# A change to a kernel

A Trainium2 kernel in Tile. Each change is traced through the code before it is run; then its result is given, and at the end why.

## The inputs

From the reference program:

~~~python
D_MODEL = 1024
BATCH = 1
SEQ = 1024
DEPTH = 1
CTX_LEN = 256
GRID_W = 64
A_CHUNK = 2 * GRID_W
A_WIDTH = D_MODEL
A_GROUPS = 8
A_GROUP_DIM = A_WIDTH // A_GROUPS
GLA_HEADS = 4
GLA_DK = D_MODEL // 2
GLA_DV = D_MODEL
GLA_HEAD_K = GLA_DK // GLA_HEADS
GLA_HEAD_V = GLA_DV // GLA_HEADS
GLA_GATE_RANK = 16
GLA_TAU = 16.0
GLA_CHUNK = 64
N_EXPERTS = 16
N_EXPERT_GROUPS = 4
EXPERTS_PER_GROUP = N_EXPERTS // N_EXPERT_GROUPS
TOP_K = 2
D_EXPERT = 3 * D_MODEL // 2
MOE_BLOCK = 128
EPS = 1e-6
IN_SIZES = (2 * A_WIDTH, GLA_DK, GLA_DK, GLA_DV, GLA_DV, GLA_GATE_RANK, GLA_GATE_RANK, 2 * D_MODEL)
IN_COLS = sum(IN_SIZES)
kernel_name = "hybrid_gmlp_gla_moe_diffusion_block"
_drawn_inputs = setup_inputs
def setup_inputs(seed: int = 0) -> dict:
    key = jax.random.key(seed)
    ks = iter(jax.random.split(key, 32))
    nrm = lambda shape, std: jax.random.normal(next(ks), shape, jnp.float32) * std
    L = DEPTH
    return {
        "x": nrm((BATCH, SEQ, D_MODEL), 1.0),
        "c": nrm((BATCH, D_MODEL), 1.0),
        "ctx": nrm((BATCH, CTX_LEN, D_MODEL), 1.0),
        "c_ctx": nrm((D_MODEL,), 1.0),
        "w_mod": nrm((L, D_MODEL, 6 * D_MODEL), 0.5 * D_MODEL ** -0.5),
        "b_mod": nrm((L, 6 * D_MODEL), 0.01),
        "g_norm1": 1.0 + nrm((L, D_MODEL), 0.01),
        "g_norm2": 1.0 + nrm((L, D_MODEL), 0.01),
        "w_in": nrm((L, D_MODEL, IN_COLS), D_MODEL ** -0.5),
        "w_gate2": nrm((L, 2, GLA_GATE_RANK, GLA_DK), GLA_GATE_RANK ** -0.5),
        "b_gate2": nrm((L, 2, GLA_DK), 0.1),
        "gla_norm_g": 1.0 + nrm((L, GLA_DV), 0.01),
        "sgu_ln_g": 1.0 + nrm((L, A_WIDTH), 0.01),
        "sgu_ln_b": nrm((L, A_WIDTH), 0.01),
        "sgu_w": nrm((L, A_GROUPS, A_CHUNK, A_CHUNK), A_CHUNK ** -0.5),
        "sgu_b": 1.0 + nrm((L, A_GROUPS, A_CHUNK), 0.01),
        "w_branch_a": nrm((L, A_WIDTH, D_MODEL), A_WIDTH ** -0.5),
        "w_branch_b": nrm((L, GLA_DV, D_MODEL), GLA_DV ** -0.5),
        "b_branch": nrm((L, 2 * D_MODEL), 0.01),
        "w_out": nrm((L, D_MODEL, D_MODEL), D_MODEL ** -0.5),
        "w_router": nrm((D_MODEL, N_EXPERTS), D_MODEL ** -0.5),
        "b_router": nrm((N_EXPERTS,), 0.01),
        "w_exp_gate": nrm((L, N_EXPERTS, D_MODEL, D_EXPERT), D_MODEL ** -0.5),
        "w_exp_up": nrm((L, N_EXPERTS, D_MODEL, D_EXPERT), D_MODEL ** -0.5),
        "w_exp_down": nrm((L, N_EXPERTS, D_EXPERT, D_MODEL), D_EXPERT ** -0.5),
        "g_final": 1.0 + nrm((D_MODEL,), 0.01),
    }
def setup_inputs(seed=0):
    import zlib
    import numpy as np
    out = dict(_drawn_inputs(seed))
    spreads = {}
    factors = {'ctx': 3.81,
     'c_ctx': 5.384,
     'g_norm1': 5.775,
     'g_norm2': 18.203,
     'b_gate2': 4.632,
     'gla_norm_g': 99.708,
     'sgu_ln_g': 94.17,
     'sgu_ln_b': 92.332,
     'sgu_b': 64.0,
     'b_branch': 28.855,
     'b_router': 33.769,
     'g_final': 168.021}
    for name, (base, spread) in spreads.items():
        noise = np.random.default_rng([zlib.crc32(name.encode()), seed]).standard_normal(out[name].shape)
        drawn = base * np.exp(spread * noise) if base else spread * noise
        out[name] = __import__('jax').numpy.asarray(drawn.astype(out[name].dtype))
    for name, factor in factors.items():
        out[name] = (out[name] * factor).astype(out[name].dtype)
    return out
~~~

## The kernel

This version passes the check below. Parts that the changes do not touch are left out, as marked.

~~~python
import numpy as np
import concourse.bacc as bacc
import concourse.bass as bass
import concourse.tile as tile
from concourse import bass_utils, mybir
F32 = mybir.dt.float32
F32R = mybir.dt.float32r
BF16 = mybir.dt.bfloat16
I32 = mybir.dt.int32
U32 = mybir.dt.uint32
AF = mybir.ActivationFunctionType
ALU = mybir.AluOpType
# ... lines 13 to 16 left out
S = 1024
D = 1024
CT = 256
E = 16
# ... lines 21 to 31 left out
FIRST = "x1 i w0 x2 q0 w1 w2 q1 w3 w4 w5 w6 w7".split()
STEPS = """N1 C10 M0 C11 C12 P0 C13 N2 W36 L3 C20 C21 S0 Q0 M1 C22 C23 P1 G00 Q1 M2 G01 P2 Q2 M3 G02 P3 S1 Q3 M4 G03 P4 G10 G11 Q4 M5 G12 P5 G13 F Q5 M6
G04 G14 P6 L4 Q6 M7 G05 P7 G15 N3 Q7 D3 G06 G16 G07 G17 N4"""
ROWS = False
GA, SIDE = 1, (2, 2, 2, 2, 2, 2, 2, 2)
VORD = [2, 3, 4, 5, 0, 1, 6, 7, 8, 9]
AHEAD = 10
PC = [(0, 1, 2), (3,), (4,), (5, 6, 7)]
XAP = True
# ... lines 41 to 47 stand in the diff
C_C, C_CC, C_G1, C_BB, C_BM, C_GLA, C_LNG = 0, 8, 16, 24, 40, 56, 64
N_COLS = 72
W_CHUNKS = ([("v", 3072 + 264 * i, 264) for i in range(4)]
            + [("k", 2560 + 256 * i, 256) for i in range(2)]
            + [("q", 2048 + 256 * i, 256) for i in range(2)]
            + [("r", 4096 + 256 * i, 256) for i in range(4)]
            + [("gb", 6176 + 256 * i, 256) for i in range(4)]
# ... lines 55 to 64 left out
def constants():
# ... lines 66 to 74 left out
    i = np.concatenate([
        (s % 64) <= t64, (s % 64) >= t64,
        2 * (s + 128 * (np.arange(16) // 2)[None, :]) + (np.arange(16) % 2)[None, :],
        np.broadcast_to(2 * (S + np.arange(CAP) % TRASH)[:, None], (CAP, 16)).reshape(128, 144),
# ... lines 79 to 87 left out
    sl = np.zeros((128, 4, 16), np.float32)
    sl[:, 0] = RANK
    sl[:, 1] = 128 + 32 * np.array(UNITS)
    sl[:, 2] = 16.0 ** ((e - 1) % 5)
    sl[:, 3] = 15 - e + 65536 * (e == 0)
    c = np.arange(128)[None, :]
    z = np.concatenate([
        np.broadcast_to(16 * c, (128, 128)), 32 + 0 * s, 1 + 0 * s, -(S + s), S + s,
# ... lines 96 to 98 left out
    return f, i, g.reshape(128, 96), ((s - t) % 32 == 0).astype(np.float32), z, sl.reshape(128, 64)
# ... lines 100 to 103 left out
def lay_out(x, c, ctx, c_ctx, w_mod, b_mod, g_norm1, g_norm2, w_in, w_gate2, b_gate2, gla_norm_g, sgu_ln_g,
# ... lines 105 to 117 left out
    A["g2"] = np.repeat(f(np.asarray(g_norm2)[0].reshape(2, 4, 128)), 32, 1)
# ... lines 119 to 135 left out
    wgu = np.stack([w.reshape(E, 4, 2, 128, 3, 4, 128) for w in (wg, wu)], 6)
    A["w_gu"] = np.ascontiguousarray(wgu.transpose(0, 4, 1, 3, 2, 5, 6, 7).reshape(E, 12, 128, 2048))
    A["w_d"] = np.ascontiguousarray(wd.reshape(E, 6, 2, 128, D).transpose(0, 1, 3, 2, 4).reshape(E, 6, 128, 2048))
    A["kf"], A["ki"], A["kg"], A["k32"], A["kz"], A["ks"] = constants()
    return A
def body(tc, A, out):
    nc = tc.nc
    V, SC, PE, GP, SP = nc.vector, nc.scalar, nc.tensor, nc.gpsimd, nc.sync
    dr = tc.alloc_tile_pool(name="dr", bufs=1, space=DRAM)
    def scratch(shape, name, dt=F32):
        return dr.tile(list(shape), dt, name=name)
    kT_d = scratch((128, 4, S), "kT_d")
    qT_d = scratch((128, 4, S), "qT_d")
    v_d = scratch((S, 2, D), "v_d", F32R)
    vh_d = scratch((S, D), "vh_d")
    u_d = scratch((128, 8, S), "u_d")
    ma_d = scratch((128, 8, S), "ma_d")
    ga_d = scratch((128, 8, S), "ga_d")
    r_d = scratch((S, D), "r_d")
    gbl_d = scratch((128, 8, S), "gbl_d")
    o_d = scratch((S, D), "o_d")
# ... lines 157 to 159 left out
    x1_d = scratch((S + TRASH, D), "x1_d")
    h2_d = scratch((S + TRASH, 4 * QW), "h2_d")
    cp = tc.alloc_tile_pool(name="cp", bufs=1)
    ps = tc.alloc_tile_pool(name="ps", bufs=1, space=PSUM)
# ... lines 164 to 166 left out
    def ax(name="ax"):
        return ps.tile([128, 512], F32, name=name, tag="ax", bufs=AXB)
    kf = cp.tile([128, 384], F32, name="kf")
    ident, ones, rankm = (kf[:, 128 * i:128 * i + 128] for i in range(3))
    cols = cp.tile([128, N_COLS], F32, name="cols")
    SP.dma_start(cols, A["cols"])
    mods = cp.tile([128, 2, 16], F32, name="mods")
# ... lines 174 to 180 stand in the diff
    def rstd(dst, ssum, n, scale, pool):
        m = pool.tile([128, n], F32, name="rs_m", bufs=3)
        V.tensor_scalar(m, ssum, scale, EPS, op0=ALU.mult, op1=ALU.add)
        y = pool.tile([128, n], F32, name="rs_y", bufs=3)
        t = pool.tile([128, n], F32, name="rs_t", bufs=3)
        V.tensor_scalar(t.bitcast(I32), m.bitcast(I32), 1, None, op0=ALU.logical_shift_right)
        V.tensor_scalar(y.bitcast(I32), t.bitcast(I32), -1, 0x5F3759DF, op0=ALU.mult, op1=ALU.add)
        for i in range(3):
            V.tensor_mul(t, y, y)
            V.scalar_tensor_tensor(t, t, -0.5, m, op0=ALU.mult, op1=ALU.mult)
            V.scalar_tensor_tensor(dst if i == 2 else y, t, 1.5, y, op0=ALU.add, op1=ALU.mult)
    hp = tc.alloc_tile_pool(name="hp", bufs=1)
    WMAX = 8 * 264
    off = {}
    o0 = 0
    for ch in W_CHUNKS:
        off.setdefault(ch[0], []).append((o0, ch[2]))
        o0 += 8 * ch[2]
    def split(raw, n, k, hi_pool, tag="w"):
        wh = hi_pool.tile([128, WMAX], F32R, name="wh", tag="wh", bufs=2)
        wl = hi_pool.tile([128, WMAX], F32R, name="wl", tag="wl", bufs=2)
        SC.activation(wh[:, :n], raw[:, :n], AF.Copy)
        V.tensor_sub(wl[:, :n], raw[:, :n], wh[:, :n].bitcast(F32))
        w = n // k
        return (wh[:, :n].rearrange("p (k n) -> p k n", k=k), wl[:, :n].rearrange("p (k n) -> p k n", k=k))
# ... lines 206 to 212 left out
    def gemm(acc, Wst, Wmv, kk):
        n, tot = 0, 3 * kk
        for k in range(kk):
            for a, b in ((0, 0), (0, 1), (1, 0)):
                end = PE.matmul(acc, Wst[a](k), Wmv[b](k), start=n == 0, stop=n == tot - 1)
                n += 1
        return end
# ... lines 220 to 222 left out
    gp = tc.alloc_tile_pool(name="gp", bufs=1)
    lrT = gp.tile([98, CT + S], F32R, name="lrT")
    cx = tc.alloc_tile_pool(name="cx", bufs=1)
    ctx_kT = cx.tile([128, 4, CT], F32, name="ctx_kT")
    ctx_v = cx.tile([128, 2, 2, D], F32R, name="ctx_v")
    xp = tc.alloc_tile_pool(name="xp", bufs=1)
    wp = tc.alloc_tile_pool(name="wp", bufs=2, side="right", reuse_waits="tile")
    x0 = tc.alloc_tile_pool(name="x0", bufs=1, side="right")
    H = (lambda t0, tn: tuple(lambda k, a=a: a[:, k, t0 % 512:t0 % 512 + tn] for a in hx[t0 // 512]))
    HC = (lambda t0, tn: (lambda k: hch[:, k, t0:t0 + tn], lambda k: hcl[:, k, t0:t0 + tn]))
    W_ = (lambda w, c0, cn: (lambda k: w[0][:, k, c0:c0 + cn], lambda k: w[1][:, k, c0:c0 + cn]))
    def value_tile(j, w, i):
# ... lines 235 to 237 left out
        end = gemm(p[:, :264], src(t0, 128), W_(w, 0, 264), 8)
# ... lines 239 to 242 left out
        if i >= 2:
            GP.dma_start(v_d[t0:t0 + 128, :, cs], s)
        if j == 3:
            lr = tv.tile([128, 3, 32], F32, name="lr", bufs=4)
            V.tensor_copy(lr, p[:, None, 232:264].to_broadcast([128, 3, 32]))
            lrs.append((lr, i))
            if len(lrs) > 2:
                with tc.issue_after(end.ins):
                    low_rank(*lrs.pop(0))
    lrs = []
    def low_rank(lr, i):
        pt = ax()
        PE.transpose(pt[0:96, 0:128], lr.rearrange("p a b -> p (a b)"), ident)
        ts = slice(128 * i, 128 * i + 128)
        SC.activation(lrT[0:96, ts], pt[0:96, 0:128], AF.Copy)
        V.tensor_sub(lrT[32:64, ts], pt[32:64, 0:128], lrT[32:64, ts].bitcast(F32))
    silp = x0.tile([128, 8, 32], F32, name="silp")
    GP.memset(silp, 0.0)
    SC.activation(sil.rearrange("p k j -> p j k"), cols[:, 0:16].rearrange("p (j k) -> p j k", j=2), AF.Silu)
    GP.tensor_copy(silp[:, :, 0:2], sil)
# ... lines 263 to 269 left out
    def normed_rows(m):
        st = x0.tile([128, 2, 2], F32, name="st", bufs=2)
        for j in range(2):
            sq = x0.tile([128, D], BF16, name="sq", bufs=1)
            SC.activation(sq, xs_[m][j], AF.Square, accum_out=st[:, 0, j:j + 1])
        rstd(st[:, 1, :], st[:, 0, :], 2, 1.0 / D, x0)
        for j in range(2):
            if m in SCS:
                SC.activation(xs_[m][j], xs_[m][j], AF.Copy, scale=st[:, 1, j:j + 1])
            else:
                V.tensor_scalar(xs_[m][j], xs_[m][j], st[:, 1, j:j + 1], None, op0=ALU.mult)
    def turned(m, k0):
        xt = xs_[m]
        p = mm("xnt")
        for k in range(2):
            for j in range(2):
                c = 128 * (k0 + k)
                PE.transpose(p[:, 256 * k + 128 * j:256 * k + 128 * j + 128], xt[j][:, c:c + 128], ident)
        return p.rearrange("p (k t) -> p k t", k=2)
    def modulate(m):
        s = int(m == 0)
        hi, lo = (hch, hcl) if m == 0 else (a[:, :, 256 * (1 - m % 2):256 * (2 - m % 2)] for a in hx[(m - 1) // 2])
        for k0 in range(0, 8, 2):
            p = turned(m, k0)
            t = x0.tile([128, 2, 256], F32, name="t", bufs=2)
            for k in range(2):
                c = k0 + k
                if k in MODS:
                    SC.activation(t[:, k], p[:, k], AF.Identity, scale=mods[:, s, 8 + c:9 + c], bias=mods[:, s, c:c + 1])
                else:
                    V.tensor_scalar(t[:, k], p[:, k], mods[:, s, 8 + c:9 + c], mods[:, s, c:c + 1], op0=ALU.mult,
                                    op1=ALU.add)
            SC.activation(hi[:, k0:k0 + 2], t, AF.Copy)
            V.tensor_sub(lo[:, k0:k0 + 2], t, hi[:, k0:k0 + 2].bitcast(F32))
# ... lines 304 to 316 left out
    def mod_block(c):
# ... lines 318 to 321 left out
        for k in range(8):
            q = 32 * (k % 4)
            PE.matmul(p[q:q + 32, 0:256], silp[:, k, :], w[:, k, :], start=k < 4, stop=k >= 4, tile_position=(0, q))
# ... lines 325 to 327 left out
    def mod_cols(c):
        row, p = mrow[c], mm("modt")
        for u in range(2):
            PE.matmul(p[:, 2 * u:2 * u + 2], row[:, 128 * u:128 * u + 128], pick, start=True, stop=True)
# ... lines 332 to 335 left out
        V.tensor_scalar(mods[:, :, 8 + c], mods[:, :, 8 + c], 1.0, cols[:, C_G1 + c:C_G1 + c + 1], op0=ALU.add,
                        op1=ALU.mult)
# ... lines 338 to 353 left out
    GP.memset(junk, 0.0)
    def warm(n):
        p = ps.tile([128, 512], F32, name="warm", tag="gt", bufs=1)
        for _ in range(n):
            PE.matmul(p[:, 0:256], junk[:, 0:128], junk, start=True, stop=True)
# ... lines 359 to 364 left out
    def copied(m, k0):
        dst = raw[k0 // 4][:, k0 % 4:k0 % 4 + 2, 256 * m - 256:256 * m]
        if k0 % 4:
            SC.activation(dst, turned(m, k0), AF.Copy)
        else:
            V.tensor_copy(dst, turned(m, k0))
    def q_mod(c):
        r = raw[c // 4][:, c % 4]
        hi, lo = (a[:, c] for a in hx[0])
        V.tensor_scalar(r, r, mods[:, 0, 8 + c:9 + c], mods[:, 0, c:c + 1], op0=ALU.mult, op1=ALU.add)
        SC.activation(hi, r, AF.Copy)
        V.tensor_sub(lo, r, hi.bitcast(F32))
    def q_split(j):
        r = wraws[j]
        wh, wl = (wp.tile([128, WMAX], F32R, name=t, tag=t, bufs=2) for t in ("wh", "wl"))
        for h in range(2):
            hs = slice(1024 * h, 1024 * h + 1024)
            SC.activation(wh[:, hs], r[:, hs], AF.Copy)
            V.tensor_sub(wl[:, hs], r[:, hs], wh[:, hs].bitcast(F32))
        wq_[j] = tuple(a[:, 0:2048].rearrange("p (k n) -> p k n", k=8) for a in (wh, wl))
    def q_part(j, c):
        hi, lo = (a[:, c] for a in hx[0])
        for i in range(2):
            wh, wl = (w[:, c, 128 * i:128 * i + 128] for w in wq_[j])
            for n, (a, b) in enumerate(((wh, hi), (wl, hi), (wh, lo))):
                PE.matmul(accs[2 * j + i], a, b, start=c + n == 0, stop=(c, n) == (7, 2))
    def q_out(p, cc, t0):
        s = x0.tile([128, 512], F32, name="ks", bufs=2)
        SC.activation(s, p, AF.Copy, scale=128.0 ** -0.5)
# ... lines 394 to 436 left out
    tv = tc.alloc_tile_pool(name="tv", bufs=1, reuse_waits="tile")
    t1 = tc.alloc_tile_pool(name="t1", bufs=1, reuse_waits="tile")
    def mod_chunk(n):
        acc = t1.tile([128, 512], F32, name="macc", bufs=2)
# ... lines 441 to 522 left out
    sp = tc.alloc_tile_pool(name="sp", bufs=1, side="right", reuse_waits="tile")
# ... lines 524 to 549 left out
        SC.activation(l, l, AF.Exp, scale=-1.0)
        SC.activation(l, l, AF.Ln, bias=1.0)
        V.scalar_tensor_tensor(l, p, 0.0, l, op0=ALU.min, op1=ALU.subtract)
        r = l if d == 0 else l[:, ::-1]
        V.tensor_tensor_scan(r, starts, r, 0.0, op0=ALU.mult, op1=ALU.add)
        return la
    def gla_block(d, t0, kT, v, qT, pool, at=None, mk=None):
        f = d
        sec = 1 - f
        last = 63 if d == 0 else 0
# ... lines 560 to 581 left out
        if qT is not None:
# ... lines 583 to 587 left out
            pa = ax("att")
# ... lines 589 to 619 left out
    t1 = tc.alloc_tile_pool(name="t1", bufs=1, reuse_waits="tile")
# ... lines 621 to 623 left out
    side, ends = [], []
# ... lines 625 to 658 left out
    t1 = tc.alloc_tile_pool(name="t1", bufs=1, reuse_waits="tile")
    mk = sp.tile([128, 2, 64], I32, name="mk")
    SP.dma_start(mk.rearrange("p a b -> p (a b)"), A["ki"][:, 0:128])
    at = [sp.tile([128, 4, 128], F32, name=f"at{d}") for d in range(2)]
# ... lines 663 to 676 left out
    for i in range(8):
        for d in range(2):
# ... lines 679 to 701 left out
            ss = t1.tile([128, 8], F32, name="ss", bufs=2)
# ... lines 703 to 725 left out
    ps = tc.alloc_tile_pool(name="ps1", bufs=1, space=PSUM, reuse_waits="tile")
    MMB, AXB = 5, 3
    t1 = tc.alloc_tile_pool(name="t1", bufs=1, reuse_waits="tile")
# ... lines 729 to 747 left out
    zp = tc.alloc_tile_pool(name="zp", bufs=1, side="right", reuse_waits="tile")
    t2 = tc.alloc_tile_pool(name="t2", bufs=1, side="right", reuse_waits="tile")
# ... lines 750 to 797 left out
    t3 = tc.alloc_tile_pool(name="t3", bufs=1, reuse_waits="tile")
# ... lines 799 to 807 left out
    for j in range(4):
        w = wload(A["w_a"][j], 2048, 8)
        for cc in range(2):
            c = 2 * j + cc
            for t0 in (0, 512):
# ... lines 813 to 815 left out
                g0 = t3.tile([128, 512], F32, name="g0", bufs=2)
# ... lines 817 to 821 left out
    mt1, mt0 = (tc.alloc_tile_pool(name=f"mt{i}", bufs=1, side="right", reuse_waits="tile") for i in (1, 0))
    mT = [[mt.tile([128, 4, 8, 128], F32R, name=f"m{x}") for x in range(2)] for mt in (mt0, mt1)]
    GB = (lambda j: (lambda k: gbh[j][:, k, :], lambda k: gbl[j][:, k, :]))
    for j in range(4):
        w = wload(A["w_b"][j], 2048, 8)
        for cc in range(2):
            c = 2 * j + cc
            for th in range(2):
# ... lines 830 to 832 left out
                g0 = t3.tile([128, 512], F32, name="g0", bufs=2)
# ... lines 834 to 850 left out
    t1 = tc.alloc_tile_pool(name="t1", bufs=1, reuse_waits="tile")
    wo = []
    for j in range(4):
# ... lines 854 to 857 left out
        else:
            wh = t1.tile([128, 8, 256], F32R, name=f"woh{j}")
            wl = t1.tile([128, 8, 256], F32R, name=f"wol{j}")
# ... lines 861 to 886 left out
    def out_gemm(i, p, pieces):
        for n in pieces:
            q, k0 = n // 2, 4 * (n % 2)
# ... lines 890 to 894 left out
    def fetch(i):
        xt = t1.tile([128, D], F32, name="xt", bufs=2)
        SP.dma_start(xt, A["x"][128 * i:128 * i + 128])
        x1 = t1.tile([128, D], F32, name="x1", bufs=2)
        xa = t1.tile([128, D], F32, name="xa", bufs=1)
        h2 = t1.tile([128, 4, QW], F32, name="h2", bufs=2)
        ss = t1.tile([128, 4], F32, name="ss", bufs=2)
        R = t1.tile([128, 9, 16], F32, name="R", bufs=3)
        T = t1.tile([128, 24], F32, name="T", bufs=3)
        st_[i] = xt, x1, xa, h2, ss, R, T
    def residual(i, h, p):
        xt, x1, xa, h2, ss, _, _ = st_[i]
        hs = slice(512 * h, 512 * h + 512)
        V.tensor_mul(x1[:, hs], p, gt1[:, hs])
        end = V.tensor_add(x1[:, hs], x1[:, hs], xt[:, hs])
        SC.activation(h2[:, 2 * h:2 * h + 2, 0:256], x1[:, hs].rearrange("p (a b) -> p a b", a=2), AF.Square,
                      accum_out=ss[:, h:h + 1])
# ... lines 912 to 915 left out
    def turned_rows(i, h, hT):
        x1 = st_[i][1]
# ... lines 918 to 921 left out
    def second_rstd(i):
        ss = st_[i][4]
        V.tensor_add(ss[:, 2:3], ss[:, 0:1], ss[:, 1:2])
        rstd(ss[:, 3:4], ss[:, 2:3], 1, 1.0 / D, t1)
    def second_norm(i, last=False):
        xt, x1, xa, h2, ss, _, _ = st_[i]
        for h in range(2):
            if last:
                hs = slice(512 * h, 512 * h + 512)
                scaled = SC.activation(xa[:, hs], xa[:, hs], AF.Copy, scale=ss[:, 3:4])
                end = GP.tensor_add(h2[:, 2 * h:2 * h + 2, 0:256], xa[:, hs].rearrange("p (a b) -> p a b", a=2),
# ... lines 933 to 938 left out
    def logits(hT, last=False):
# ... lines 940 to 953 left out
    def choose(i, p):
        _, _, _, h2, ss, R, T = st_[i]
# ... lines 956 to 958 left out
        SC.activation(pr, L, AF.Exp, bias=T[:, 0:1])
# ... lines 960 to 969 left out
    def choose_in_group(i):
        _, _, _, h2, ss, R, T = st_[i]
# ... lines 972 to 987 left out
    def finish(i):
# ... lines 989 to 991 left out
        GP.memset(h2[:, :, 258:QW], 0.0)
        V.tensor_scalar(h2[:, :, 256:258], T[:, None, 8:10].to_broadcast([128, 4, 2]), T[:, 6:7], None, op0=ALU.mult)
        SC.dma_start(h2_d[128 * i:128 * i + 128], h2.rearrange("p h c -> p (h c)"))
    def place(i):
        _, _, _, _, _, R, T = st_[i]
        t16 = R[:, 5, :]
        p = ax("pos")
        PE.matmul(p[:, 0:16], ones, cum, start=True, stop=False)
        PE.matmul(p[:, 0:16], rankm, t16, start=False, stop=True)
        ts = R[:, 7, :]
        oh1, oh2, t16, u16 = (R[:, q, :] for q in range(3, 7))
        V.scalar_tensor_tensor(ts, p[:, 0:16], 16.0, kg[:, 0, :], op0=ALU.mult, op1=ALU.add)
        own_row(i)
        V.tensor_add(cum, cum, t16)
        for j, oh in ((0, oh1), (1, oh2)):
            V.scalar_tensor_tensor(u16, oh, 1.0, ts, op0=ALU.mult, op1=ALU.mult, accum_out=T[:, 20 + j:21 + j])
        tix[i] = cp.tile([128, 2], I32, name="tix", bufs=2)
        placed.append(V.tensor_copy(tix[i], T[:, 20:22]))
    def own_row(i):
        R = st_[i][5]
        V.tensor_scalar(own[:, i, :], kz[:, 0:128], R[:, 7, 0:1], R[:, 5, 0:1], op0=ALU.is_equal, op1=ALU.mult)
        V.tensor_copy(tri[:, i, 3:4], R[:, 4, 0:1])
    def own_rows():
        p = ax("own")
        for i in range(8):
            PE.matmul(p[:, 0:4], own[:, i, :], tri[:, i, :], start=i == 0, stop=i == 7)
        f = t1.tile([128, 4], F32, name="f3")
# ... lines 1019 to 1023 left out
        placed.append(V.tensor_copy(tk0, f[:, 0:1]))
        V.tensor_copy(ch0, f[:, 3:4])
    def scatter(i):
        for j in range(2):
            st = GP.indirect_dma_start(out=tab, out_offset=bass.IndirectOffsetOnAxis(ap=tix[i][:, j:j + 1], axis=0),
                                       in_=tok[:, 2 * i + j:2 * i + j + 1], in_offset=None)
            for o in scat:
                tc.declare_no_dep(st.ins, o.ins, reason="each entry of the table is written once")
            scat.append(st)
    order = [(e, n, i) for e in range(E) for n, k in (("w_gu", 12), ("w_d", 6)) for i in range(k)]
    pages = []
    used = [0, 0]
    def page_tile(shape):
        n = used[0] % 10
        used[0] += 1
        if n < 2:
            return wp.tile(shape, F32, name="praw", tag="wraw", bufs=2)
        if n < 6:
            return wq.tile(shape, F32, name="raw", bufs=4)
        return wp.tile(shape, F32, name="praw", tag=("wh", "wl")[n % 2], bufs=2)
# ... lines 1044 to 1047 left out
    def load():
        e, n, i = order.pop(0)
        raw = page_tile([128, 2048])
        pages.append([raw, None])
# ... lines 1052 to 1064 left out
    def page():
        raw_pages(1)
        hl = part(0)
        pages.pop(0)
        return tuple(hl[:, j, :].rearrange("p (k n) -> p k n", k=2) for j in range(2))
    for i in range(8):
# ... lines 1071 to 1073 left out
        if i == 4:
            mt0.release()
            wq = tc.alloc_tile_pool(name="wq", bufs=1, side="right", reuse_waits="tile")
# ... lines 1077 to 1094 left out
        end = residual(i, 1, p[1])
# ... lines 1096 to 1110 left out
    with tc.issue_after(end.ins):
# ... lines 1112 to 1118 left out
    with tc.issue_after(nt.ins):
# ... lines 1120 to 1123 left out
    PE.matmul(p[:, 0:16], ones, cum, start=True, stop=True)
    with tc.issue_after(placed[-1].ins):
# ... lines 1126 to 1128 left out
    ep_ = tc.alloc_tile_pool(name="ep", bufs=1, reuse_waits="tile")
    ps = tc.alloc_tile_pool(name="ps2", bufs=1, space=PSUM, reuse_waits="tile")
    def pt(name, tag, bufs):
        return ps.tile([128, 512], F32, name=name, tag=tag, bufs=bufs)
    h2_quarter = h2_d.rearrange("t (g c) -> (t g) c", g=4)
    def gather(dst, src, idx):
        return GP.indirect_dma_start(out=dst, out_offset=None, in_=src,
# ... lines 1136 to 1144 left out
    with tc.issue_after(counted.ins), tc.issue_after(scaled.ins):
# ... lines 1146 to 1150 left out
    with tc.issue_after(first_xa[1].ins):
# ... lines 1152 to 1161 left out
    tkA, chA, tkB, chB = tks[:, 0], chs[:, 0], tks[:, 1:3], chs[:, 1:3]
# ... lines 1163 to 1165 left out
    def places():
        X = mybir.AxisListType.X
        sq = [128, 16, 16]
        key = ep_.tile([128, 16], F32, name="key")
        V.scalar_tensor_tensor(key, cf, 16.0, ks[:, 3], op0=ALU.mult, op1=ALU.add)
        w = ep_.tile(sq, F32, name="w16")
        V.tensor_tensor(w, key[:, None, :].to_broadcast(sq), key[:, :, None].to_broadcast(sq), op=ALU.is_gt)
        rank = ep_.tile([128, 16], F32, name="rank")
        V.tensor_reduce(rank, w, axis=X, op=ALU.add)
        sel = ep_.tile(sq, F32, name="sel", tag="sel")
        V.tensor_tensor(sel, ks[:, 0, :, None].to_broadcast(sq), rank[:, None, :].to_broadcast(sq), op=ALU.is_equal)
        f = ep_.tile([128, 5, 16], F32, name="fi")
        V.tensor_copy(f[:, 0:3], ids)
        V.tensor_scalar(f[:, 3], ks[:, 3], -1.0, 15.0, op0=ALU.mult, op1=ALU.add)
# ... lines 1180 to 1182 left out
        for i in (3, 0, 1, 2, 4):
            V.tensor_tensor(w, sel, f[:, i, None, :].to_broadcast(sq), op=ALU.mult)
# ... lines 1185 to 1191 left out
        V.tensor_scalar(tks, ids, 1, None, op0=ALU.logical_shift_right)
        V.tensor_scalar(tkB, tkB, 4, quarter, op0=ALU.mult, op1=ALU.add)
        V.tensor_scalar(chs, ids, 1, None, op0=ALU.bitwise_and)
# ... lines 1195 to 1201 left out
    ep_.tile([128, 24], F32, name="pad_e")
    zf = ep_.tile([128, 512], F32, name="zf", tag="fq", bufs=FQB)
# ... lines 1204 to 1206 left out
    xbT = ep_.tile([128, 2, 2, 128], F32, name="xbT")
    aah = ep_.tile([128, 12, 128], F32R, name="aah")
    aal = ep_.tile([128, 12, 128], F32R, name="aal")
    abT = ep_.tile([128, 3, 2, 128], F32, name="abT")
    g2A = ep_.tile([128, 2, 512], F32, name="g2A")
    SP.dma_start(g2A, mod_d[6:8][None].to_broadcast([128, 2, 512]))
    g2B = ep_.tile([128, 256], F32, name="g2B")
# ... lines 1214 to 1226 stand in the diff
            PE.matmul(acc, zz[:, 0:128], zz, start=True, stop=False)
        for i, w in enumerate(pgs):
            for j in range(n):
                for k in range(2):
                    stop = last and (i, j, k) == (len(pgs) - 1, n - 1, 1)
                    for g in range(4):
                        end = PE.matmul(acc[32 * g:32 * g + 32, 256 * j:256 * j + 256], st(j, k0 + 2 * i + k),
                                        w[:, k, 256 * g:256 * g + 256], start=n == 1 and first and (i, k) == (0, 0),
                                        stop=stop, tile_position=(0, 32 * g))
        return end
# ... lines 1237 to 1241 left out
    def prep_a(e, xa, ga, ch):
        if e == 0:
            for _ in range(10 - AHEAD):
                tc.add_manual_dep(load().ins, ga.ins.name, SYNC, reason="the rows go first")
        for h in range(2):
            p = pt("xat", "pt", 2)
            for k in range(4):
                PE.transpose(p[:, 128 * k:128 * k + 128], xa[:, 2 * h + k // 2, 128 * (k % 2):128 * (k % 2) + 128],
# ... lines 1250 to 1252 left out
    def prep_b(e, xb, ch):
# ... lines 1254 to 1256 left out
        p = pt("xbt", "pt", 2)
        for k in range(2 * n):
            PE.transpose(p[:, 128 * k:128 * k + 128], xb[:, k // 2, 128 * (k % 2):128 * (k % 2) + 128], ident)
        SC.activation(xbT[:, 0:n].rearrange("p j h t -> p (j h t)"), p[:, 0:256 * n], AF.Copy)
        return [(xb[:, j, :], ch(j)) for j in range(n)]
    def gathered(e):
        return gather_rows(tkA[:, e:e + 1]), gather_b(e, lambda j: tkB[:, j, e:e + 1])[0]
    def prep(e, rows_a, rows_b):
        return prep_a(e, *rows_a, chA[:, e:e + 1]), prep_b(e, rows_b, lambda j: chB[:, j, e:e + 1])
    def split_a(p, hi, lo):
        pv = p.rearrange("p (k t) -> p k t", t=128)
        SC.activation(hi, pv, AF.Copy)
        V.tensor_sub(lo, pv, hi.bitcast(F32))
    def put(rows, idx, dst, others=(), after=()):
        st = GP.indirect_dma_start(out=dst, out_offset=bass.IndirectOffsetOnAxis(ap=idx, axis=0), in_=rows,
                                   in_offset=None, compute_op=ALU.add)
        for o in others:
            tc.declare_no_dep(st.ins, o.ins, reason="the blocks of an expert have no token in common")
        for o in after:
            tc.add_manual_dep(st.ins, o.ins.name, SYNC, reason="sums into the same rows")
        return st
    def overflow_block(e, b, row):
        q = tc.alloc_tile_pool(name="ov", bufs=1)
        qp = tc.alloc_tile_pool(name="ovp", bufs=1, space=PSUM)
# ... lines 1281 to 1284 left out
        V.tensor_scalar(tk, idx, 1, None, op0=ALU.logical_shift_right)
        x = q.tile([128, 4, QW], F32, name="x")
        GP.indirect_dma_start(out=x.rearrange("p h c -> p (h c)"), out_offset=None, in_=h2_d,
                              in_offset=bass.IndirectOffsetOnAxis(ap=tk, axis=0))
        ch = q.tile([128, 1], I32, name="ch")
        V.tensor_scalar(ch, idx, 1, None, op0=ALU.bitwise_and)
# ... lines 1291 to 1293 left out
        g2 = q.tile([128, 2, 512], F32, name="g2")
        SP.dma_start(g2, mod_d[6:8][None].to_broadcast([128, 2, 512]))
        def turned(src, n, name):
            dst = q.tile([128, n, 128], F32, name=name)
            for k in range(n):
                p = qp.tile([128, 128], F32, name="p", bufs=2)
                PE.transpose(p, src(k), ident)
                SC.activation(dst[:, k, :], p, AF.Copy)
            return dst
        def product(xT, w, kp):
            p = [qp.tile([128, 512], F32, name=f"acc{h}", bufs=2) for h in range(2)]
            for i in range(kp[1]):
# ... lines 1306 to 1308 left out
                for j in range(2):
                    for h in range(2):
                        PE.matmul(p[h], xT[:, 2 * i + j, :], raw[:, j, 512 * h:512 * h + 512],
# ... lines 1312 to 1315 left out
        for c in range(3):
            for h, p in enumerate(product(xT, A["w_gu"], (4 * c, 4))):
                s = a[:, 4 * c + 2 * h:4 * c + 2 * h + 2, :]
                pv = p.rearrange("p (g u n) -> p g u n", g=2, u=2)
                SC.activation(s, pv[:, :, 0], AF.Silu)
                V.tensor_mul(s, s, pv[:, :, 1])
        aT = turned(lambda k: a[:, k, :], 12, "aT")
        y = q.tile([128, D], F32, name="y")
        for h, p in enumerate(product(aT, A["w_d"], (0, 6))):
            V.scalar_tensor_tensor(y[:, 512 * h:512 * h + 512], p, wt, g2[:, h, :], op0=ALU.mult, op1=ALU.mult)
        put(y, tk, x1_d)
        qp.release()
        q.release()
    XA, AA = (xah, xal), (aah, aal)
    def xb_(j, k):
        return xbT[:, j, k % 2, 32 * (k // 2):32 * (k // 2) + 32]
    def ab_(j, k):
        return abT[:, k // 4, j, 32 * (k % 4):32 * (k % 4) + 32]
    fx = {}
# ... lines 1335 to 1352 stand in the diff
            SP.dma_start(tile_[32 * g:32 * g + 32],
                         bass.AP(tensor=a.tensor, offset=a.offset + r0 + 256 * g, ap=[[0, 32], [1, 256]]))
    def put_out(rows, idx, dst, top, others=()):
        st = GP.indirect_dma_start(out=dst, out_offset=bass.IndirectOffsetOnAxis(ap=idx, axis=0), in_=rows,
                                   in_offset=None, bounds_check=top, oob_is_err=False)
# ... lines 1358 to 1364 stand in the diff
                gf = ep_.tile([128, D], F32, name="gf")
                bcast("rows", 2 * D, D, gf)
                xg = ep_.tile([128, D], F32, name="xg", tag="xa", bufs=1)
                gather(xg, x1_d, tkA[:, E - 1:E])
                gq = ep_.tile([128, 256], F32, name="gq", tag="sel")
                quarters(2 * D, gq)
                k32 = ep_.tile([128, 128], F32, name="k32")
                SP.dma_start(k32, A["k32"])
                xq = ep_.tile([128, 2, 256], F32, name="xq", tag="xb", bufs=1)
                for j in range(UNITS[E - 1]):
                    gather(xq[:, j], x1_quarter, tkB[:, j, E - 1:E])
# ... lines 1376 to 1382 stand in the diff
    before = []
    def turned_a(c, sas, sb_, U, behind):
        with tc.issue_after(behind.ins):
            p = pt("aat", "pt", 2)
            for k in range(4):
                PE.transpose(p[:, 128 * k:128 * k + 128], sas[k // 2][:, k % 2, :], ident)
            split_a(p, aah[:, 4 * c:4 * c + 4, :], aal[:, 4 * c:4 * c + 4, :])
            if U:
                p = pt("abt", "pt", 2)
                for j in range(U):
                    PE.transpose(p[:, 128 * j:128 * j + 128], sb_[:, j, :], ident)
                SC.activation(abT[:, c, 0:U].rearrange("p j t -> p (j t)"), p[:, 0:128 * U], AF.Copy)
    for e in range(E):
        U = UNITS[e]
        left = None
        for c in range(3):
            pa, pb = [pt(f"pa{h}", "pa", 4) for h in range(2)], pt("pb", "pb", 2) if U else None
            if U:
                end = block_b(U, pb, xb_, 0, raw_pages(4), True, True)
                if left:
                    turned_a(*left, end)
            for k in range(4):
                end = block_a(pa, XA, 2 * k, page(), k == 0, k == 3)
                if k == 0 and left and not U:
                    turned_a(*left, end)
            if U:
                sb_ = ep_.tile([128, 2, 128], F32, name="sb_", bufs=2)
                pv = pb.rearrange("p (j u n) -> p j u n", j=2, u=2)[:, 0:U]
                SC.activation(sb_[:, 0:U], pv[:, :, 0], AF.Silu)
                V.tensor_mul(sb_[:, 0:U], sb_[:, 0:U], pv[:, :, 1])
            sas = []
# ... lines 1414 to 1420 stand in the diff
            if c == 0:
                (xw, cw), xbw = wAB
                with tc.issue_after(mul.ins):
                    wAB_ = weight(xw, cw, "wA"), [weight(*xbw[j], f"wB{j}") for j in range(U)]
# ... lines 1425 to 1467 stand in the diff
            if last:
                V.tensor_add(xg[:, hs], xg[:, hs], ya[:, hs])
                SC.activation(sq[:, hs], xg[:, hs], AF.Square, accum_out=sl[:, 4 + h:5 + h])
        if last:
            V.tensor_add(sl[:, 6:7], sl[:, 4:5], sl[:, 5:6])
            rstd(sl[:, 7:8], sl[:, 6:7], 1, 1.0 / D, ep_)
            V.scalar_tensor_tensor(xg, xg, sl[:, 7:8], gf, op0=ALU.mult, op1=ALU.mult)
            put_out(xg, tkA[:, e:e + 1], out, S - 1, ends)
        if last:
            break
        st = [put(ya, tkA[:, e:e + 1], x1_d, (), before)]
        for j in range(U):
            st.append(put(yb[:, j], tkB[:, j, e:e + 1], x1_quarter, st, before))
        before = st
# ... lines 1482 to 1486 left out
    with tc.If(any_more > 0):
        put(ya, tkA[:, E - 1:E], x1_d)
        for j in range(UNITS[E - 1]):
            put(yb[:, j], tkB[:, j, E - 1:E], x1_quarter)
        flat = more.rearrange("o b e -> o (b e)")
        with tc.For_i(0, E, 1) as e:
            with tc.For_i(0, 7, 1) as b:
                on = nc.values_load(flat[0:1, bass.ds(b * 16 + e, 1)], min_val=0, max_val=1)
                with tc.If(on > 0):
# ... lines 1496 to 1504 stand in the diff
    rp.release()
    cp.release()
    dr.release()
def kernel(**inputs):
    A = lay_out(**{k: np.asarray(v) for k, v in inputs.items()})
    nc = bacc.Bacc("TRN2", target_bir_lowering=False, num_devices=1)
    arrays, aps = {}, {}
# ... lines 1512 to 1514 left out
    out = nc.dram_tensor("out_0_dram", (S, D), F32, kind="ExternalOutput").ap()
# ... lines 1516 to 1518 left out
    return r.results[0]["out_0_dram"].reshape(1, S, D)
~~~

## The check

Each version is built for the chip and then run in the instruction-level simulator with its race detector on. The run must end, and the outputs must be finite and agree with the reference within bounds. A version can fail by a data race, a semaphore race, a deadlock, NaN or inf, wrong values, a read of memory that it has not written, or a refusal by the build. The simulator fills memory that was never written with NaN and refuses most reads of bytes that still belong to an earlier tile. Tile gives a tile its slot at its first write; tiles of one tag take their slots in the order in which the code first writes them, while other ready work may be reordered; a deadlock over slots is found when the kernel is built.

## Change 1, to the kernel above

~~~diff
--- before.py
+++ after.py
@@ -41,7 +41,7 @@
 FQB = 1
 EPX = 1
 FOLD = 2
-TAIL = dict(g0=["f0", "f1"], g1=["g", "f2", "f3"], g2=["n0", "n1"], d0=["n2"], d2=["n3"])
+TAIL = dict(g0=["f0", "f1"], g1=["g", "f2", "f3", "n0"], g2=["n2"])
 QW = 260
 RANK = (0, 2, 10, 3, 11, 4, 12, 5, 13, 6, 14, 7, 15, 8, 9, 1)
 UNITS = tuple(0 if r == 0 else 2 if r == 1 else 1 if r < 10 else 0 for r in RANK)
@@ -174,7 +174,7 @@
     sil = cp.tile([128, 8, 2], F32, name="sil")
     cp.tile([128, 16], F32, name="pad_l")
     rp = tc.alloc_tile_pool(name="rp", bufs=1, side="right")
-    rp.tile([128, 24], F32, name="pad_r")
+    rp.tile([128, 56], F32, name="pad_r")
     def bcast(key, r0, n, tile_, eng=None):
         a = A["rows"]
         (eng or SP).dma_start(tile_, bass.AP(tensor=a.tensor, offset=a.offset + r0, ap=[[0, 128], [1, n]]))
@@ -1214,13 +1214,13 @@
     for g in range(4):
         SP.dma_start(g2B[32 * g:32 * g + 32],
                      mod_d[6 + g // 2:7 + g // 2, 256 * (g % 2):256 * (g % 2) + 256].to_broadcast([32, 256]))
-    def block_a(acc, st, k0, pg, start, stop):
+    def block_a(acc, st, k0, pg, start, stop, in_turn=False):
         wh, wl = pg
-        for k in range(2):
-            for n, (x, w) in enumerate(((0, wh), (0, wl), (1, wh))):
-                for h in range(2):
-                    end = PE.matmul(acc[h], st[x][:, k0 + k, :], w[:, k, 512 * h:512 * h + 512],
-                                    start=start and (k, n) == (0, 0), stop=stop and (k, n) == (1, 2))
+        steps = [(h, k, n) for k in range(2) for n in range(3) for h in range(2)]
+        for h, k, n in sorted(steps) if in_turn else steps:
+            x, w = ((0, wh), (0, wl), (1, wh))[n]
+            end = PE.matmul(acc[h], st[x][:, k0 + k, :], w[:, k, 512 * h:512 * h + 512],
+                            start=start and (k, n) == (0, 0), stop=stop and (k, n) == (1, 2))
         return end
     def block_b(n, acc, st, k0, pgs, first, last):
         if n > 1 and first:
@@ -1335,18 +1335,19 @@
     def rows_of(a, i):
         return a[256 * i:256 * i + 256].rearrange("(j p) c -> p j c", j=2)
     def fetched(i, pool=None):
-        fx[i] = (pool or ep_).tile([128, 2, D], F32, name="fx") if pool or i < EPX else page_tile([128, 2, D])
+        fx[i] = (pool or ep_).tile([128, 2, D], F32, name="fx", bufs=2 if pool else 1) if pool or i < EPX else page_tile([128, 2, D])
         GP.dma_start(fx[i], rows_of(x1_d, i))
     def normed(i, gf):
-        x1 = fx[i]
         sq = ep_.tile([128, D], BF16, name="fq", bufs=FQB)
-        ss = ep_.tile([128, 2, 2], F32, name="fs", bufs=2)
-        for j in range(2):
-            SC.activation(sq, x1[:, j], AF.Square, accum_out=ss[:, 0, j:j + 1])
-        rstd(ss[:, 1], ss[:, 0], 2, 1.0 / D, ep_)
-        for j in range(2):
-            V.scalar_tensor_tensor(x1[:, j], x1[:, j], ss[:, 1, j:j + 1], gf, op0=ALU.mult, op1=ALU.mult)
-        GP.dma_start(rows_of(out, i), x1)
+        ss = ep_.tile([128, 2, 4], F32, name="fs", bufs=2)
+        tiles = [fx[i + n // 2][:, n % 2] for n in range(4)]
+        for n, x1 in enumerate(tiles):
+            SC.activation(sq, x1, AF.Square, accum_out=ss[:, 0, n:n + 1])
+        rstd(ss[:, 1], ss[:, 0], 4, 1.0 / D, ep_)
+        for n, x1 in enumerate(tiles):
+            V.scalar_tensor_tensor(x1, x1, ss[:, 1, n:n + 1], gf, op0=ALU.mult, op1=ALU.mult)
+            if n % 2:
+                GP.dma_start(rows_of(out, i + n // 2), fx[i + n // 2])
     def quarters(r0, tile_):
         a = A["rows"]
         for g in range(4):
@@ -1358,7 +1359,7 @@
         for o in others:
             tc.declare_no_dep(st.ins, o.ins, reason="the blocks of an expert have no token in common")
         return st
-    def tail(at):
+    def tail(at, act, mul):
         nonlocal gf, gq, xg, xq, k32
         for n in TAIL.get(at, ()):
             if n == "g":
@@ -1376,7 +1377,8 @@
             elif n[0] == "f":
                 fetched(int(n[1]))
             else:
-                normed(int(n[1]), gf)
+                with tc.issue_after(act.ins), tc.issue_after(mul.ins):
+                    normed(int(n[1]), gf)
     gf = gq = xg = xq = k32 = None
     out_quarter = out.rearrange("t (g c) -> (t g) c", g=4)
     wAB = prep_a(0, *first_xa, ch0), []
@@ -1414,7 +1416,7 @@
             for h in range(2):
                 sa = ep_.tile([128, 2, 128], F32, name="sa", bufs=4)
                 pv = pa[h].rearrange("p (g u n) -> p g u n", g=2, u=2)
-                SC.activation(sa, pv[:, :, 0], AF.Silu)
+                act = SC.activation(sa, pv[:, :, 0], AF.Silu)
                 mul = V.tensor_mul(sa, sa, pv[:, :, 1])
                 sas.append(sa)
             left = c, sas, sb_ if U else None, U
@@ -1425,43 +1427,45 @@
                     if e == 0:
                         places()
             if e + 1 == E:
-                tail(f"g{c}")
+                tail(f"g{c}", act, mul)
             elif c == 1:
                 nxt = gathered(e + 1)
         pa, pb = [pt(f"pa{h}", "pa", 4) for h in range(2)], pt("pb", "pb", 2) if U else None
+        last = e + 1 == E
+        wA, wB = wAB_
+        ya = ep_.tile([128, D], F32, name="ya", bufs=2)
+        yb = ep_.tile([128, 2, 256], F32, name="yb", bufs=2)
         for i in range(0, 6, 3):
             if U:
                 end = block_b(U, pb, ab_, 2 * i, raw_pages(3), i == 0, i == 3)
                 if i == 0:
                     turned_a(*left, end)
-            if i == 3 and e + 1 < E:
+            if i == 3 and not last:
                 wAB = prep(e + 1, *nxt)
+            if i == 3 and last:
+                sl = ep_.tile([128, 16], F32, name="sl")
+                sq = ep_.tile([128, D], BF16, name="fq", bufs=FQB)
+                for j in range(U):
+                    V.scalar_tensor_tensor(yb[:, j], pb[:, 256 * j:256 * j + 256], wB[j], g2B, op0=ALU.mult,
+                                           op1=ALU.mult)
+                    V.tensor_add(xq[:, j], xq[:, j], yb[:, j])
+                    SC.activation(sq[:, 256 * j:256 * j + 256], xq[:, j], AF.Square, accum_out=sl[:, 8 + j:9 + j])
             for k in range(i, i + 3):
-                end = block_a(pa, AA, 2 * k, page(), k == 0, k == 5)
+                end = block_a(pa, AA, 2 * k, page(), k == 0, k == 5, last and k == 5)
                 if k == 0 and not U:
                     turned_a(*left, end)
-                if e + 1 == E and k % 2:
-                    tail(f"d{k - 1}")
-        ya = ep_.tile([128, D], F32, name="ya", bufs=2)
-        yb = ep_.tile([128, 2, 256], F32, name="yb", bufs=2)
-        last = e + 1 == E
-        wA, wB = wAB_
-        if last:
-            sl = ep_.tile([128, 16], F32, name="sl")
-            sq = ep_.tile([128, D], BF16, name="fq", bufs=FQB)
-        for j in range(U):
+                if last and k == 4:
+                    p = pt("sums", "pt", 2)
+                    with tc.issue_after(end.ins):
+                        PE.matmul(p[:, 0:U], k32, sl[:, 8:8 + U], start=True, stop=True)
+                    rstd(sl[:, 10:10 + U], p[:, 0:U], U, 1.0 / D, ep_)
+                    ends = []
+                    for j in range(U):
+                        V.scalar_tensor_tensor(xq[:, j], xq[:, j], sl[:, 10 + j:11 + j], gq, op0=ALU.mult,
+                                               op1=ALU.mult)
+                        ends.append(put_out(xq[:, j], tkB[:, j, e:e + 1], out_quarter, 4 * S - 1, ends))
+        for j in range(0 if last else U):
             V.scalar_tensor_tensor(yb[:, j], pb[:, 256 * j:256 * j + 256], wB[j], g2B, op0=ALU.mult, op1=ALU.mult)
-            if last:
-                V.tensor_add(xq[:, j], xq[:, j], yb[:, j])
-                SC.activation(sq[:, 256 * j:256 * j + 256], xq[:, j], AF.Square, accum_out=sl[:, 8 + j:9 + j])
-        if last:
-            p = pt("sums", "pt", 2)
-            PE.matmul(p[:, 0:U], k32, sl[:, 8:8 + U], start=True, stop=True)
-            rstd(sl[:, 10:10 + U], p[:, 0:U], U, 1.0 / D, ep_)
-            ends = []
-            for j in range(U):
-                V.scalar_tensor_tensor(xq[:, j], xq[:, j], sl[:, 10 + j:11 + j], gq, op0=ALU.mult, op1=ALU.mult)
-                ends.append(put_out(xq[:, j], tkB[:, j, e:e + 1], out_quarter, 4 * S - 1, ends))
         for h in range(2):
             hs = slice(512 * h, 512 * h + 512)
             V.scalar_tensor_tensor(ya[:, hs], pa[h], wA, g2A[:, h, :], op0=ALU.mult, op1=ALU.mult)
@@ -1496,9 +1500,10 @@
                     at_ = nc.values_load(flat[0:1, bass.ds(e + 112, 1)], min_val=0, max_val=15)
                     row = nc.values_load(flat[0:1, bass.ds(e + 128, 1)], min_val=128, max_val=192)
                     overflow_block(at_, b, row)
-        np_ = tc.alloc_tile_pool(name="np", bufs=1)
-        for t in range(4):
-            fetched(t, np_)
+        np_ = tc.alloc_tile_pool(name="np", bufs=2)
+        for t in range(0, 4, 2):
+            for i in range(t, t + 2):
+                fetched(i, np_)
             normed(t, gf)
         np_.release()
     ep_.release()
~~~

### Trace

1. The hunks, in order.
- `TAIL`: `n0` moves to g1, `n2` to g2; `n1`, `n3`, d0, d2 go.
- `pad_r`: 24 to 56 fp32 columns in `rp`.
- `block_a`: new `in_turn`, which sorts the 12 matmuls by `h`; tag `pa`.
- `fetched`: `fx` gets `bufs=2` when a pool is passed.
- `normed`: four row tiles from `fx[i]`, `fx[i + 1]`; `ss` [128, 2, 4]; `rstd` with n=4; two stores to `out`.
- `tail(at, act, mul)`: `normed` under two `issue_after`.
- `act` is named.
- Expert loop: `ya`, `yb` created earlier; the last expert's B work moves into the `i` loop; tags `fq`, `pt`, `pb`.
- Overflow branch: pool `np` with `bufs=2`, loop in pairs.

2. `block_a`. The default `steps` runs k, n, h as before. Sorted, it gives (0,0,0)..(0,1,2), then (1,0,0)..(1,1,2). `in_turn` holds only at `k == 5`, where `start` is False and `stop` falls on (k, n) = (1, 2) once per `h`. `pa[0]` and `pa[1]` are separate tiles and each receives the same six products in the same order. Sums are unchanged.

3. Row coverage. `normed(0)` reads `fx[0][:,0]`, `fx[0][:,1]`, `fx[1][:,0]`, `fx[1][:,1]` and stores rows 0..255 at n=1, rows 256..511 at n=3. `normed(2)` covers 512..1023. f0, f1 are fetched at g0; `g` writes `gf` before `n0` in the g1 list; f2, f3 precede `n2`. Every read has its writer, and `ss[:, 0, 0:4]` is filled by four `accum_out` writes before `rstd`.

4. Do the `fx` pages outlive their slot? With `EPX = 1`, `fx[1..3]` come from `page_tile`, a ten-step rotation over `wraw` (2), `raw` (4), `wh` (2), `wl` (2). The fetches stand where they stood, so `used[0]` takes the same values. Before, `fx[1]` and `fx[2]` were released at g2 and d0, `fx[3]` at d2; now at g1, g2, g2. Releases move earlier in code order. `load` and `raw_pages` are partly left out.

5. `issue_after(act.ins)` and `issue_after(mul.ins)`. Both instructions are traced before `normed`; `act` waits on `pa[1]`, `mul` on `act`. The edges point backward in code order. Could `act` at c=1 depend on `normed(0)`? Only through a page slot held by `fx[1]`, and step 4 needs care here: likely no page of c=1 needs it. Likewise, likely no page of c=2 needs the slots of `fx[2]`, `fx[3]`. Likely no cycle forms.

6. Tag `fq`, one slot. Order of tiles: `zf`, `sq` of `normed(0)`, `sq` of `normed(2)`, `sq` at `i == 3`. The last is read-free junk written by the B squares and by `SC.activation(sq[:, hs], xg[:, hs], ...)`. Formerly it was created after the d2 `normed`; now no `normed` follows it in the loop, so its long life blocks nothing until the `If` body, as before.

7. The last expert. `RANK[15] = 1`, so `UNITS[15] = 2` and U=2. At i=0, `block_b(..., True, False)` zeroes `pb` and adds k0=0..5; at i=3 it adds 6..11 with `last`. The moved `V.scalar_tensor_tensor(yb[:, j], pb[...], wB[j], g2B, ...)` stands after that call, so it reads the finished sum, columns 0..255 and 256..511. One PSUM input, on VectorE. `wA, wB = wAB_` was set at c=0; `xq` was gathered at g1. `sl[:, 8:10]` is written by two `accum_out`. `pb` has its own bank, apart from the `pa` banks being written.

8. `sums` at `k == 4`. `pt("sums", "pt", 2)`: the previous `pt` tiles are `aat` and `abt` from `turned_a` at i=0, whose readers need nothing later; `prep` is skipped for the last expert. The matmul has `start=True` between `pa` accumulations. The Trainium skill, PSUM, states that a first matmul clears the written-bits only of its own bank, and `p` is another live tile than `pa[h]`, so the open groups keep their bits. `rstd` writes `sl[:, 10:12]`, distinct from columns 4..9. `ends` is set here and used later in the `put_out(xg, ...)`. `range(0 if last else U)` avoids a second `yb` write.

9. Order of stores into `out`. `normed` stores all 1024 rows, and `put_out` overwrites the last expert's rows afterwards. All four row stores are still traced (g1, g2) before any `put_out` (k=4). The Trainium skill, DMA, warns that a shared queue does not order two DMAs, so the order must be Tile's write-after-write wait on `out`. Only `ends` entries are exempted by `declare_no_dep`; the `normed` stores are not. The tracked pair keeps its direction, `normed` store first.

10. `ya`, `yb` created earlier. Slots are given at first write, and the first writes keep their order across experts: two buffers each, one tile per expert. The earlier `tile()` call holds nothing.

11. Overflow branch. `fx` at [128, 2, 1024] fp32 is 8192 bytes per partition; `bufs=2` makes 16384, against 8192 before. t=0: two tiles live, both normed and stored; t=2 reuses the slots after the stores. Two slots match the two live tiles, so no slot deadlock. Tags `fq` and `fs` come from `ep_` as before; `rstd` tags now mix n=4, 2, 1 and size to the largest.

12. Space. `np` grows by 8192 bytes while `ep_` and the page pools may be live. `ov` in the same branch holds `x` (4160), `g2` (4096), `y` (4096), `aT` (6144), `a` (at least 6144 by its 12×128 indexing): 24640 bytes or more, and it is released before `np` is allocated. 16384 fits in that room. `pad_r` goes from 96 to 224 bytes, 128 more; `fs` from 16 to 32 bytes and `rs_*` to at most 16 bytes per slot, nil or a few hundred bytes after padding. The full total cannot be formed, since many allocations are left out.

13. VectorE neighbours. The new operands all start at partition 0 over 128 partitions, so no pair of inputs starts in different quadrants. The removed `tail(f"d{k - 1}")` calls carried only `normed`, whose work has moved.

14. Weighing. No certain fault was found. The riskiest access is the early read of `pb` and the early `put_out` into `out_quarter`; the first is closed by its place after `block_b(..., i == 3)`, the second by both `normed` calls being traced at g1 and g2 without a `declare_no_dep`. Remaining possible faults, in order: lack of SBUF space from the 128 extra bytes of `pad_r` at a tight phase, then a slot cycle through unprinted page code. The version is expected to pass.

Verdict before the run: it passes the check (chance of passing: 82 in 100).

### Result

The version passed the check. It also gave the right result on a Trainium2 chip.

## Why change 1 passed

A near version deadlocked:

~~~text
DeadlockException: Deadlock detected!
Tile fx_19826 (needed by I-19827, InstDMACopy from kernel.py::1339) is waiting for a slot of tag 'fx' (without tag= or offset=, a tile's tag is its name) of pool 'np' (bufs=1); all of that tag's slots are held by fx_19824.
If the tiles on a line above must be live at the same time, raise bufs= for their tag or give some of them another tag.
  line 1521, in kernel: with tile.TileContext(nc) as tc:
~~~

From that version to this one:

~~~diff
--- before.py
+++ after.py
@@ -1336,5 +1336,5 @@
         return a[256 * i:256 * i + 256].rearrange("(j p) c -> p j c", j=2)
     def fetched(i, pool=None):
-        fx[i] = (pool or ep_).tile([128, 2, D], F32, name="fx") if pool or i < EPX else page_tile([128, 2, D])
+        fx[i] = (pool or ep_).tile([128, 2, D], F32, name="fx", bufs=2 if pool else 1) if pool or i < EPX else page_tile([128, 2, D])
         GP.dma_start(fx[i], rows_of(x1_d, i))
     def normed(i, gf):
@@ -1501,5 +1501,5 @@
                     row = nc.values_load(flat[0:1, bass.ds(e + 128, 1)], min_val=128, max_val=192)
                     overflow_block(at_, b, row)
-        np_ = tc.alloc_tile_pool(name="np", bufs=1)
+        np_ = tc.alloc_tile_pool(name="np", bufs=2)
         for t in range(0, 4, 2):
             for i in range(t, t + 2):
~~~

The easiest place to break is the overflow branch. The new `normed` builds `tiles = [fx[i + n // 2][:, n % 2] for n in range(4)]`, and one `rstd(ss[:, 1], ss[:, 0], 4, ...)` needs the squares of all four row tiles before either store. So `fx[t]` and `fx[t + 1]` must be live together. In pool `np` both are named `fx`, and the message states the rule: without `tag=`, a tile's tag is its name, and tiles that must be live at once need more `bufs` or another tag.

The near version had one slot. `fx_19824` held it, `fx_19826` waited for it at the load I-19827, and the holder's store depends on an `rstd` that needs the waiting tile. Tile found this while building, so no program resulted. This version has `bufs=2 if pool else 1` in `fetched` and `bufs=2` on the pool: two slots of 8192 bytes for two tiles. No run with either line alone is shown.

The kernel before the change was safe with one slot because `fetched(t, np_)` and `normed(t, gf)` handled one tile at a time. In the main path only `fx[0]` uses tag `fx` of `ep_`; the others come from `page_tile`.

The trace in hindsight. Step 11 decided it: two 8192-byte slots for two live tiles.

The release points of step 4 and the byte counts of steps 11 and 12 recount.

Steps 4 and 5 rested on left-out `load` and `raw_pages` lines, step 9 on Tile's tracking of `out`, step 12 on partly unprinted allocations. The build settles both doubts of step 14, space and slot cycle.

To carry over. When a change merges the work on several tiles into one step, count at every call site, rarely taken branches included, how many tiles of one tag must be live together, and compare that with the tag's `bufs`.
